# A change to a kernel

A Trainium2 kernel in Tile. Each change is traced through the code before it is run; then its result is given, and at the end why.

## The inputs

From the reference program:

~~~python
D_MODEL = 1024
BATCH = 1
SEQ = 256
DEPTH = 2
N_MIXERS = 2
N_REC_LAYERS = (DEPTH + 1) // 2
N_ATT_LAYERS = DEPTH // 2
EPS = 1e-6
D_RNN = D_MODEL
RG_BLOCKS = 4
RG_BW = D_RNN // RG_BLOCKS
CONV_W = 4
RG_C = 8.0
H_ATT = 16
D_QK = 64
D_V = 64
D_LAT = 128
H_IDX = 8
D_IDX = 64
TOPK_MAX = 256
Q_BLOCK = 128
ATT_SCALE = D_QK ** -0.5
IDX_W_SCALE = (H_IDX ** -0.5) * (D_IDX ** -0.5)
ATT_IN_SPLITS = [H_ATT * D_QK,
                 H_ATT * D_QK + D_LAT,
                 H_ATT * D_QK + D_LAT + H_IDX * D_IDX,
                 H_ATT * D_QK + D_LAT + H_IDX * D_IDX + D_IDX]
ATT_IN_DIM = ATT_IN_SPLITS[-1] + H_IDX
NUM_BUCKETS = 32
MAX_DISTANCE = 128
MAX_EXACT = NUM_BUCKETS // 2
D_FF = 4 * D_MODEL
DEPTH_2 = 1
GRID_W = 64
CTX_LEN = 256
D_BRANCH = D_MODEL // 2
NA_HEAD_DIM = 64
NA_HEADS = D_BRANCH // NA_HEAD_DIM
WIN_ROWS = 8
WIN_COLS = 16
Q_COLS = 16
BAND_COLS = min(Q_COLS + WIN_COLS, GRID_W)
SHORT_CONV_W = 3
CONF_CONV_W = 31
N_BRANCH = 3
NEG_INF = -1e30
def setup_inputs(seed=0):
    out = dict(first_inputs(seed))
    for name, value in second_inputs(seed + 1).items():
        if name != "x":
            out[name + "_2"] = value
    return out
def setup_inputs(seed=0):
    import zlib
    import numpy as np
    out = dict(_drawn_inputs(seed))
    spreads = {}
    factors = {'rec_b_a': 8.0,
     'rec_b_x': 8.0,
     'att_kv_norm_g': 7.488,
     'ctx_2': 2.742,
     'q_norm_g_2': 8.0,
     'k_norm_g_2': 8.0,
     'rpb_2': 52.912,
     'conv_conf_b_2': 8.0,
     'ln_conf_g_2': 5.851,
     'ln_conf_b_2': 25.811}
    for name, (base, spread) in spreads.items():
        noise = np.random.default_rng([zlib.crc32(name.encode()), seed]).standard_normal(out[name].shape)
        drawn = base * np.exp(spread * noise) if base else spread * noise
        out[name] = __import__('jax').numpy.asarray(drawn.astype(out[name].dtype))
    for name, factor in factors.items():
        out[name] = (out[name] * factor).astype(out[name].dtype)
    return out
~~~

## The kernel

This version passes the check below. Parts that the changes do not touch are left out, as marked.

~~~python
import math
from contextlib import ExitStack
import numpy as np
import concourse.bass as bass
import concourse.tile as tile
from concourse import mybir
from concourse._compat import with_exitstack
F32 = mybir.dt.float32
F32R = mybir.dt.float32r
BF = mybir.dt.bfloat16
AF = mybir.ActivationFunctionType
ALU = mybir.AluOpType
AX = mybir.AxisListType
PSUM = bass.MemoryType.PSUM
DRAM = bass.MemoryType.DRAM
BOFF = 3000
P = 128
S = 256
# ... lines 19 to 30 left out
LOWEST = -3e38
# ... lines 32 to 55 left out
def _constants():
    ident = np.eye(P, dtype=np.float32)
# ... lines 58 to 69 left out
    return ident, noncausal, onehot, win[:, ::-1]
# ... lines 71 to 76 left out
def _layout(i):
    i = {k: np.asarray(v) for k, v in i.items()}
    a = {}
    st = np.stack
    ident, noncausal, onehot, win = _constants()
    a["ident"], a["noncausal"], a["onehot"], a["win"] = ident, noncausal, onehot, win
# ... lines 83 to 95 left out
    a["vecs"] = np.concatenate([v[n] for n, _ in VEC_SPEC], axis=1)
# ... lines 97 to 117 left out
    hb = 512
    a["w_qkvz"] = st([_rows(w[:, c * hb:(c + 1) * hb], r * 256, 2) for c in (1, 2, 0, 3) for r in range(4)])
    a["w_cc"] = st([_cols_of(w, c * hb + P * j) for j in range(4) for c in (8, 9)]
                   + [_cols_of(w, 10 * hb + P * j) for j in range(4)])
    a["w_bb"] = st([_cols_of(w, c * hb + P * j) for j in range(4) for c in (5, 6, 4, 7)])
    a["w_gate"] = st([_cols_of(w, 11 * hb + b * D + 256 * jp + P * j)
# ... lines 124 to 135 left out
    return {k: np.ascontiguousarray(x) for k, x in a.items()}
class _Ctx:
    pass
def _tile_stack(ctx, tc, ins, out):
    nc = tc.nc
    K = _Ctx()
# ... lines 142 to 146 left out
    const = ctx.enter_context(tc.tile_pool(name="const", bufs=1))
# ... lines 148 to 156 left out
    def ps(name, tag="ps"):
        return psum.tile([P, 512], F32, name=name, tag=tag)
    xt = [act.tile([P, D], F32, name=f"x{t}") for t in range(2)]
    ident = const.tile([P, P], F32, name="ident")
    vecs = const.tile([P, NV], F32, name="vecs")
    nc.sync.dma_start(xt[0], ins["x"][0])
    nc.scalar.dma_start(ident, ins["ident"])
    nc.sync.dma_start(xt[1], ins["x"][1])
    nc.scalar.dma_start(vecs, ins["vecs"])
    def turned(o, src):
        return nc.tensor.transpose(o, src, ident)
    zero = const.tile([P, S], BF, name="zero")
    nc.vector.memset(zero, 0.0)
    warm_ps = psum.tile([P, 512], F32, name="warm_ps", tag="acc")
    def warm(n):
        for _ in range(n):
# ... lines 173 to 177 left out
    neg_half = const.tile([P, 1], F32, name="neg_half")
# ... lines 179 to 187 left out
    def wt_part(raw, hi, lo, src, sl):
        nc.sync.dma_start(raw[:, sl], src[:, sl])
        a = nc.scalar.activation(hi[:, sl], raw[:, sl], AF.Copy)
        wt.last = (nc.gpsimd if K.pool else nc.vector).tensor_sub(lo[:, sl], raw[:, sl], hi[:, sl].bitcast(F32))
# ... lines 192 to 203 left out
    def prod_a(o, c, xT, nk=KT, k0=0, col=0):
        for k in range(nk):
            mm3(o, [h[:, k0 + k, col * P:(col + 1) * P] for h in c], xT[k], k == 0, k == nk - 1)
# ... lines 207 to 212 left out
    def prod_rows(acc, src, k0, xk, first, last, order, late=False):
        c = [wt(src[k0 + k], 1) for k in range(2)]
        if late:
            for xi in range(2):
                for h, t in order:
                    for k in range(2):
                        for n, w in enumerate(c[k][:2 - xi]):
# ... lines 220 to 248 left out
    def rms_stat(src, scratch_name, power=neg_half, n=D):
        sq = sm.tile([P, D], F32, name="sq", tag="sq", bufs=1)
        s = sm.tile([P, 1], F32, name="ssq")
        nc.scalar.activation(sq[:, :n], src, AF.Square, accum_out=s)
        m = sm.tile([P, 1], F32, name="ms")
        nc.vector.tensor_scalar(m, s, 1.0 / n, EPS, op0=ALU.mult, op1=ALU.add)
# ... lines 255 to 257 left out
    def transposed(src, gname, order, w_next, mid, end):
# ... lines 259 to 262 left out
        def turn(t, half):
            b = banks[t, half] = ps("xT_ps")
            for i in range(4):
                k = 4 * half + i
                m = turned(b[:, i * P:(i + 1) * P], src[t][:, k * P:(k + 1) * P])
                if i == 0:
                    pin(m)
# ... lines 270 to 273 left out
        def highs(t, half):
            for k, sl, hi, lo in parts(t, half):
                pin(nc.scalar.activation(hi, sl, AF.Copy, scale=vec(gname, k)))
        def lows(t, half):
            for k, sl, hi, lo in parts(t, half):
                pin(nc.vector.scalar_tensor_tensor(lo, sl, vec(gname, k), hi.bitcast(F32),
# ... lines 280 to 284 left out
        turn(ta, 0)
        turn(ta, 1)
# ... lines 287 to 293 left out
        turn(tb, 0)
# ... lines 295 to 299 left out
        turn(tb, 1)
# ... lines 301 to 304 left out
    def transposed_first(x, gname, w, pool):
# ... lines 306 to 308 left out
        def mean_square(t):
            sq = sm.tile([P, D], F32, name="sq", tag="sq", bufs=1)
            s = sm.tile([P, 1], F32, name="ssq")
            pin(nc.scalar.activation(sq, x[t], AF.Square, accum_out=s))
            m = sm.tile([P, 1], F32, name="ms")
            pin(nc.vector.tensor_scalar(m, s, 1.0 / D, EPS, op0=ALU.mult, op1=ALU.add))
# ... lines 315 to 317 left out
        def normed(t, r):
            n = pool.tile([P, D], F32, name=f"xn{t}")
            K.normed = pin(nc.vector.tensor_scalar(n, x[t], r, None, op0=ALU.mult)).ins
            src.append(n)
# ... lines 322 to 326 left out
        for pr in range(KT // 2):
            b = ps("xT_ps")
# ... lines 329 to 332 left out
            banks.append(b)
        warm(WARM2)
        for pr, b in enumerate(banks):
            xh = act.tile([P, 2, S], F32R, name=f"xTh{2 * pr}")
            xl = act.tile([P, 2, S], F32R, name=f"xTl{2 * pr}")
            for j in range(2):
                pin(nc.scalar.activation(xh[:, j], b[:, j * S:(j + 1) * S], AF.Copy, scale=vec(gname, 2 * pr + j)))
# ... lines 340 to 344 left out
    def row_bcast(cols, name):
        b = ps("rb_ps")
        for t in range(2):
            m = nc.tensor.matmul(b[:, t * P:(t + 1) * P], cols[t].to_broadcast([P, P]), ident, start=True, stop=True)
# ... lines 349 to 355 left out
    def add_to_x(t, h):
        acc, scale = K.sums
        with tc.high_priority(offset=BOFF):
            sl = xt[t][:, h * 512:(h + 1) * 512]
            if scale is None:
                m = nc.vector.tensor_add(sl, sl, acc[t][h])
            else:
                m = nc.vector.scalar_tensor_tensor(sl, acc[t][h], scale[t], sl, op0=ALU.mult, op1=ALU.add)
            pin(m)
    def accs():
        return [[ps("acc_ps", "acc") for h in range(2)] for t in range(2)]
    def rec_layer():
        with tc.tile_pool(name="rec", bufs=2) as rp, tc.tile_pool(name="rec1", bufs=1) as r1:
            xT, first = transposed_first(xt, "mix0", ins["w_rec_in"][0], r1)
            def gate_constants():
# ... lines 371 to 382 left out
                eng.tensor_scalar(d, y, 2.0, None, op0=ALU.add)
# ... lines 384 to 391 left out
                eng.tensor_scalar(q, s2, 1.0 / 17, 1.0 / 15, op0=ALU.mult, op1=ALU.add)
                for m in (13, 11, 9, 7, 5, 3, 1):
                    eng.tensor_tensor(q, q, s2, op=ALU.mult)
                    eng.tensor_scalar(q, q, 1.0 / m, None, op0=ALU.add)
# ... lines 396 to 399 left out
                eng.tensor_tensor(sp4, q, ng, op=ALU.add)
                sp4n = r1.tile([P, 8], F32, name="sp4n")
                eng.tensor_scalar(sp4n, sp4, -1.0, None, op0=ALU.mult)
                hb = r1.tile([P, 16], F32, name="half_b")
                with tc.issue_after(rms_stat.last.ins):
                    eng.tensor_scalar(hb, vec("ba", 0, 16), 0.5, None, op0=ALU.mult)
                return sp4, sp4n, hb
            st = {}
            def phase1(n):
                b = ps("xr_ps", "ps" if n else "acc")
# ... lines 410 to 424 left out
                for j in range(2):
                    ct = 2 * n + j
                    nc.scalar.activation(xc[:, j], xr[:, j], AF.Identity, scale=vec("cw", 24 + ct),
                                         bias=vec("cb", ct))
                for j in range(2):
                    ct = 2 * n + j
                    for k in range(1, 4):
                        nc.vector.scalar_tensor_tensor(xc[:, j, k:], xr[:, j, :S - k], vec("cw", 8 * (3 - k) + ct),
                                                       xc[:, j, k:], op0=ALU.mult, op1=ALU.add)
                split(xc, hi, lo)
                st[n] = dict(xc=xc, hi=hi, lo=lo)
            def gate_rows(n):
                b = st[n]["g"] = ps("g_ps")
# ... lines 438 to 443 left out
            def phase2(n):
# ... lines 445 to 448 left out
                for m in range(2):
                    b = ps("ri_ps")
                    for j in range(2):
                        prod_a(b[:, j * S:(j + 1) * S], c, xk, nk=2, k0=m * 2, col=j)
                    pb.append(b)
# ... lines 454 to 457 left out
                for j in range(2):
                    ct = 2 * n + j
                    nc.scalar.activation(thr[:, j], pb[0][:, j * S:(j + 1) * S], AF.Tanh, scale=0.5,
                                         bias=hb[:, ct:ct + 1])
                    nc.scalar.activation(thi[:, j], pb[1][:, j * S:(j + 1) * S], AF.Tanh, scale=0.5,
                                         bias=hb[:, 8 + ct:9 + ct])
                    nc.scalar.activation(a[:, j], thr[:, j], AF.Exp, scale=sp4n[:, ct:ct + 1],
                                         bias=sp4n[:, ct:ct + 1])
                    nc.scalar.activation(tt[:, j], thr[:, j], AF.Tanh, scale=sp4[:, ct:ct + 1],
                                         bias=sp4[:, ct:ct + 1])
# ... lines 468 to 472 left out
                st["last"] = nc.vector.scalar_tensor_tensor(v[:, n], asq, 1.0, tt, op0=ALU.add, op1=ALU.mult)
                gx = r1.tile([P, 2, S], F32, name=f"gx{n}")
                nc.vector.scalar_tensor_tensor(gx, thi, 1.0, z["xc"], op0=ALU.add, op1=ALU.mult)
                z.update(a=a, gx=gx, beta=v[:, n])
            def roots():
                for n in range(4):
                    st["root"] = nc.scalar.activation(st["v"][:, n], st["v"][:, n], AF.Sqrt, scale=0.25)
                    behind(st["root"], st["last"])
            yT = {}
            def phase3(n):
# ... lines 483 to 487 left out
                for j in range(2):
                    nc.vector.tensor_tensor_scan(out=hs[:, j], data0=z["a"][:, j], data1=u[:, j], initial=0.0,
                                                 op0=ALU.mult, op1=ALU.add)
# ... lines 491 to 498 left out
            sp4, sp4n, hb = gate_constants()
# ... lines 500 to 507 left out
            for n in range(4):
                with tc.high_priority(offset=0):
# ... lines 510 to 516 left out
    def mlp(l, mt, hook):
# ... lines 518 to 530 left out
        def up_early(xT):
            first.append(ps("up_ps"))
            up_half(xT, [len(first) - 1], range(4))
        xT = transposed(xt, f"mlp{l}", order, lambda: ws.append(wt(w_up[1], KT)), up_early, up_early)
# ... lines 535 to 538 left out
        for t in range(2):
# ... lines 540 to 542 left out
            sc.append(r2)
        acc = accs()
        def up(g):
# ... lines 546 to 551 left out
            if 0 < g < 15:
                b = ps("up_ps")
# ... lines 554 to 558 left out
            for j in range(2):
                b = first[j] if g == 0 else ps("up_ps")
# ... lines 561 to 572 left out
        for g in range(16):
            cur = up(g)
            hook(g)
            if prev is not None and g < 15:
                down(g - 1, prev)
            if g < 15:
                prev = cur
        tail_rows(acc, ins[f"w_down{l}"], [(2 * g, [[m[:, k * S:(k + 1) * S] for m in hT] for k in range(2)])
                                          for g, hT in ((14, prev), (15, cur))])
        K.sums = acc, sc
    def att_layer():
        with tc.tile_pool(name="att", bufs=1) as a1, tc.tile_pool(name="att2", bufs=2) as a2:
            att_body(a1, a2)
    def att_body(a1, a2):
        K.pin = True
        c = [wt(ins["w_att_in"][0], 4)]
        cki = []
        def cki_rows(xT):
            if not cki:
                cki.append(ps("cki_ps"))
            t = len(cki) - 1
            o = cki[0][:, t * S:(t + 1) * S]
            for i in range(2):
                for k in range(KT):
                    xk = xT[k][i][:, t * P:(t + 1) * P]
                    for n, h in enumerate(c[k // 4][:2 - i]):
                        nc.tensor.matmul(o, xk, h[:, k % 4, :], start=i + k + n == 0, stop=i == 1 and k == KT - 1)
            cki.append(t)
        xT = transposed(xt, "mix1", (0, 1), lambda: c.append(wt(ins["w_att_in"][1], 4)), cki_rows, cki_rows)
        wq = [wt(ins["w_att_in"][2 + i], KT) for i in range(2)]
        K.pin = False
        rs = [rms_stat(xt[t], "r") for t in range(2)]
        b = cki[0]
        tz = a1.tile([P, 16, S], F32, name="tz")
        def load_tz(qs, after):
            for q in qs:
# ... lines 609 to 617 stand in the diff
        nc.vector.tensor_scalar(low[:, P:], noncausal, LOWEST, None, op0=ALU.mult)
        wis = []
        rB = row_bcast(rs, "rB")
        rB2 = rB[:, None, :].to_broadcast([P, 2, S])
        cks = []
        for t in range(2):
            v = a1.tile([P, 200], F32, name=f"cki{t}")
            nc.vector.tensor_scalar(v, b[:, t * S:t * S + 200], rs[t], None, op0=ALU.mult)
            rc = rms_stat(v[:, :P], "rc", n=P)
            kk = a2.tile([P, 2, 64], F32, name="ki2")
            nc.vector.tensor_copy(kk, v[:, None, P:P + 64].to_broadcast([P, 2, 64]))
            w = a1.tile([P, 8], F32, name=f"wi{t}")
            nc.vector.tensor_scalar(w, v[:, 192:200], IDX_W_SCALE, None, op0=ALU.mult)
            wis.append(w)
            cn = a2.tile([P, P], F32, name="cn")
            nc.vector.tensor_scalar(cn, v[:, :P], rc, None, op0=ALU.mult)
            cks.append((kk.rearrange("p a b -> p (a b)"), cn))
        K.pin = True
        wq += [wt(ins["w_att_in"][4 + i], KT) for i in range(2)]
        qiT = []
        def qi_pair(j, between=lambda: None):
            b = ps("qi_ps")
            for i in range(2):
                prod_a(b[:, i * S:(i + 1) * S], wq[2 * j + i], xT)
                if i == 0:
                    between()
            q = a1.tile([P, 2, S], F32, name=f"qiT{j}")
# ... lines 645 to 647 left out
        cT_ps = ps("cT_ps")
# ... lines 649 to 655 left out
        kiT = a1.tile([P, S], F32, name="kiT")
        cTh = a1.tile([P, S], F32R, name="cTh")
        cTl = a1.tile([P, S], F32R, name="cTl")
        qw = []
        def next_q():
            K.pool = len(qw) in (2, 3)
            qw.append(wt(ins["w_att_in"][6 + len(qw)], KT))
            K.pool = False
        def turned_c():
            turn_c()
            pin(nc.scalar.activation(kiT, cT_ps[:, S:], AF.Copy))
            pin(nc.scalar.activation(cTh, cT_ps[:, :S], AF.Copy, scale=vec("kvg")))
# ... lines 668 to 673 left out
        kT = []
        def k_part(j):
            b = ps("k_ps")
# ... lines 677 to 679 left out
            k = a1.tile([P, 2, S], F32, name=f"kT{j}")
            nc.scalar.activation(k.rearrange("p a b -> p (a b)"), b, AF.Copy)
            kT.extend([k[:, 0], k[:, 1]])
        vt = [a1.tile([P, D], F32, name=f"v{t}") for t in range(2)]
        def v_part(h):
            for t in range(2):
                b = ps("v_ps")
# ... lines 687 to 691 left out
        msk = []
        def scores(t):
            nk = P * (t + 1)
            sc = [a1.tile([P, nk], F32, name=f"score{t}_{i}") for i in range(2)]
            prev = low[:, S - nk:]
            hb = 512 // nk
            parts = []
            for g in range(8 // hb):
                b = ps("sc_ps")
                par, base = g % 2, (g // 2) * 2 * hb
                hl = [base + par + 2 * j for j in range(hb)]
                o = par * 64
                for j, h in enumerate(hl):
                    nc.tensor.matmul(b[:, j * nk:(j + 1) * nk], qiT[h // 2][o:o + 64, t * P:(t + 1) * P],
                                     kiT[o:o + 64, :nk], start=True, stop=True)
                r = a2.tile([P, 512], F32, name="sc_r")
                rl = nc.scalar.activation(r, b, AF.Relu)
                if t == 0:
                    load_tz((2 * g, 2 * g + 1), rl)
                for j, h in enumerate(hl):
                    pin(nc.vector.scalar_tensor_tensor(sc[0], r[:, j * nk:(j + 1) * nk], wis[t][:, h:h + 1], prev,
                                                       op0=ALU.mult, op1=ALU.add))
                    prev = sc[0]
                yield
            for rd in range(8):
                mx = a2.tile([P, 8], F32, name="top8")
                pin(nc.vector.max(out=mx, in_=sc[rd % 2]))
# ... lines 719 to 725 stand in the diff
            pin(nc.vector.scalar_tensor_tensor(dg, sc[0][:, nk - P:], TAKEN_CUT, noncausal,
                                               op0=ALU.is_gt, op1=ALU.max))
            pin(nc.vector.tensor_scalar(m[:, nk - P:], dg, NEG, None, op0=ALU.mult))
            msk.append(m)
        qT = []
        def q_half(i):
            if i == len(qw):
                next_q()
            if i % 2 == 0:
                q_half.b = ps("q_ps", "acc")
            b = q_half.b
            j = i % 2
            prod_a(b[:, j * S:(j + 1) * S], qw[i], xT)
            if j:
                q = a1.tile([P, 2, S], F32, name=f"qT{i // 2}")
                m = nc.vector.scalar_tensor_tensor(q, b.rearrange("p (j s) -> p j s", j=2), 0.125, rB2,
                                                   op0=ALU.mult, op1=ALU.mult)
                if K.pin:
                    pin(m)
                qT.extend([q[:, 0], q[:, 1]])
        oTh = [a1.tile([P, 4, S], F32R, name=f"oT_hi{hf}") for hf in range(2)]
        oTl = [a1.tile([P, 4, S], F32R, name=f"oT_lo{hf}") for hf in range(2)]
        class Group:
# ... lines 749 to 781 stand in the diff
            pp = ps("pT_ps")
            for j in range(len(hl)):
                for kt in range(t + 1):
                    turned(pp[:, j * nk + kt * P:j * nk + (kt + 1) * P],
                           sl[:, j, kt * P:(kt + 1) * P])
            pT = a2.tile([P, len(hl), nk], F32, name="pT", tag="pT", bufs=3)
            with tc.high_priority(offset=QOFF):
                if it % 2:
                    nc.scalar.activation(pT.rearrange("p a b -> p (a b)"), pp, AF.Copy)
                else:
                    nc.vector.tensor_copy(pT.rearrange("p a b -> p (a b)"), pp)
            return pT
        def weigh(gr, it, sl, hl, pT):
            hf, t = gr.hf, gr.t
            if gr.o is None:
                gr.o = ps("o_ps")
            for j, h in enumerate(hl):
                c = hf * 512 + h * 64
                for kt in range(t + 1):
                    m = nc.tensor.matmul(gr.o[:, h * 64:(h + 1) * 64], pT[:, j, kt * P:(kt + 1) * P],
                                         vt[kt][:, c:c + 64], start=kt == 0, stop=kt == t)
                    if j == 0 and kt == 0:
                        tc.keep_in_program_order(m)
            gr.left -= 1
            if gr.left == 0:
                rd = a2.tile([P, 8], F32, name="rden")
                nc.vector.reciprocal(rd, gr.den)
                ob = a2.tile([P, 8, 64], F32, name="o_sb")
                nc.vector.tensor_mul(ob, gr.o.rearrange("p (h d) -> p h d", h=8),
                                     rd[:, :, None].to_broadcast([P, 8, 64]))
                gr.ob = ob
                done.append(gr)
        done = []
        def finish():
            while done:
                gr = done.pop(0)
                hf, t = gr.hf, gr.t
                oT_ps = ps("oT_ps")
                for j in range(4):
                    m = turned(oT_ps[:, j * P:(j + 1) * P],
                               gr.ob[:, 2 * j:2 * j + 2].rearrange("p h d -> p (h d)"))
                    if j == 0:
                        tc.keep_in_program_order(m)
                split(oT_ps.rearrange("p (j s) -> p j s", j=4), oTh[hf][:, :, t * P:(t + 1) * P],
                      oTl[hf][:, :, t * P:(t + 1) * P])
        accl = []
        oc = {}
        def out_step(g, h, t):
            if not accl:
                accl.append(accs())
            if g not in oc:
                oc[g] = [wt(ins["w_att_o"][2 * g + k], 1) for k in range(2)]
            for k in range(2):
                kk = 2 * (g % 2) + k
                prod_b(accl[0][t][h], oc[g][k], 0, h, [m[g // 2][:, kk] for m in (oTh, oTl)], t,
                       g == 0 and k == 0, g == 3 and k == 1)
        def units(*fs):
            return [lambda f=f, a=a: f(*a) for f, *a in fs]
        def run(steps, n=1):
            for _ in range(n):
                next(steps, None)
        s0, s1 = scores(0), scores(1)
        run(s0, 2)
        next_q()
        for _ in range(4):
            run(s1)
            run(s0)
        q_half(0)
        next_q()
        run(s0)
        run(s1)
        K.pool = True
        uv = wt(ins["w_att_ukv"][1], 1)
        K.pool = False
        run(s0)
        run(s1)
        q_half(1)
        for _ in range(2):
            run(s0)
            run(s1)
        run(s0)
        q_half(2)
        q_half(3)
        v_part(0)
        next_q()
        run(s1, 5)
        K.pin = False
        plan = {1: units((q_half, 4)), 2: units((k_part, 2), (k_part, 3)), 3: units((q_half, 5)),
                4: units((v_part, 1)), 6: units((q_half, 6)), 7: units((q_half, 7))}
        for n in range(4):
            plan[8 + n] = units(*[(out_step, n // 2, n % 2, t) for t in range(2)])
        plan[12] = units(*[(out_step, 2, h, 1) for h in range(2)])
        plan[13] = units((out_step, 3, 0, 1))
        items = []
        for hf, t in ((0, 0), (0, 1), (1, 1), (1, 0)):
# ... lines 877 to 894 stand in the diff
                                       for g in (2, 3) for k in range(2)], 0)
        K.sums = accl[0], None
    def t5_bias_rows(const):
        rb = const.tile([NBKT, 16], F32, name="rel_bias")
        nc.gpsimd.dma_start(rb, ins["rel_bias"])
        oh = const.tile([NBKT, TZW], F32, name="onehot")
        nc.gpsimd.dma_start(oh, ins["onehot"])
        b = ps("t5_ps")
        nc.tensor.matmul(b[:16, :TZW], rb, oh, start=True, stop=True)
        r = const.tile([16, TZW], F32, name="t5_sb")
        nc.vector.tensor_copy(r, b[:16, :TZW])
        rows = dram.tile([16, TZW], F32, name="t5_rows")
        nc.gpsimd.dma_start(rows, r)
        return rows
    ada = {}
    def ada_start():
        cond = vec("cond", 0, 16)
        th = sm.tile([P, 16], F32, name="silu_t", bufs=1)
        behind(nc.scalar.activation(th, cond, AF.Tanh, scale=0.5), wt.last)
        nc.vector.scalar_tensor_tensor(th, th, 1.0, cond, op0=ALU.add, op1=ALU.mult)
        nc.vector.tensor_scalar(th, th, 0.5, None, op0=ALU.mult)
        ada.update(sc=th, ad=const.tile([P, 16, 2], F32, name="ada"))
    def ada_steps(pool):
        rows = []
        yield
        for n in range(2):
            c = pool.tile([P, D], F32, name=f"ada_c{n}", bufs=1)
            behind(nc.gpsimd.dma_start(c, ins["crow"][n].to_broadcast([P, D])), K.last)
            th = pool.tile([P, D], F32, name="ada_t", bufs=1)
            behind(nc.scalar.activation(th, c, AF.Tanh, scale=0.5), K.last)
            nc.vector.scalar_tensor_tensor(c, th, 1.0, c, op0=ALU.add, op1=ALU.mult)
            rows.append(c)
        yield
        dot = pool.tile([P, 16, 2], F32, name="ada_dot", bufs=1)
        for j in range(16):
            raw = raw_tile(ins["w_adaT"][j])
            for n in range(2):
                with tc.high_priority(offset=-DOT):
                    nc.vector.tensor_tensor_reduce(out=th, in0=raw, in1=rows[n], op0=ALU.mult, op1=ALU.add,
                                                   scale=1.0, scalar=0.0, accum_out=dot[:, j, n:n + 1])
            if j < 15:
                yield
        nc.vector.scalar_tensor_tensor(ada["ad"], dot, 0.5, vec("bada", 0, 16)[:, :, None].to_broadcast([P, 16, 2]),
                                       op0=ALU.mult, op1=ALU.add)
        yield
    def gate_steps(b1):
# ... lines 941 to 944 left out
        for k in range(KT):
            yield
            nc.vector.scalar_tensor_tensor(acc, raw_tile(ins["w_adag"][k]), ada["sc"][:, 2 * k:2 * k + 1], acc,
                                           op0=ALU.mult, op1=ALU.add)
    def ada_vectors():
        ad = ada["ad"]
        mod = []
        for n in range(2):
            g = const.tile([P, 8], F32, name=f"mod_g{n}")
            nc.vector.scalar_tensor_tensor(g, ad[:, 8:16, n], 1.0, vec("ng", 0, 8), op0=ALU.add, op1=ALU.mult)
            sh = const.tile([P, 8], F32, name=f"mod_s{n}")
            nc.vector.tensor_copy(sh, ad[:, 0:8, n])
            mod.append((g, sh))
        return mod
    def modulated(src, mod, tiles, scratch):
        out_t = []
        for _ in modulated_steps(src, mod, tiles, scratch, out_t):
            pass
        return out_t
    def modulated_steps(src, mod, tiles, scratch, out_t):
        g, sh = mod
        for pr in range(KT // 2):
            b = ps("mT_ps")
# ... lines 968 to 973 left out
            for j in range(2):
                k = 2 * pr + j
                nc.scalar.activation(f[:, j], b[:, j * S:(j + 1) * S], AF.Identity, scale=g[:, k:k + 1],
                                     bias=sh[:, k:k + 1])
# ... lines 978 to 981 left out
    def block2_early(b1, b2, early):
        mod = ada_vectors()
        fgB = b1.tile([P, D], F32, name="fg_row", tag="yT_hi2")
        behind(nc.sync.dma_start(fgB, ins["fgrow"].to_broadcast([P, D])), K.last)
# ... lines 986 to 990 left out
        for rl in range(2):
            behind(nc.sync.dma_start(nb[rl * 64:(rl + 1) * 64, :8 * NBH],
                                     bass.AP(tensor=rp.tensor, offset=rp.offset + 241 + rl * 64,
                                             ap=[[1, 64], [960, 8], [1, NBH]])), K.last)
        nc.vector.memset(nb[:, 8 * NBH:], 0.0)
        for q in range(4):
            sl = nb[:, q * 768:(q + 1) * 768].rearrange("p (a b) -> p a b", b=64)
            nc.vector.tensor_tensor(sl, sl, win[:, None, :].to_broadcast([P, 12, 64]), op=ALU.add)
        def nb_ap(t, h):
            o = h * NBH + 2 * t * 64
            a = nb[:, o:o + S]
            return bass.AP(tensor=a.tensor, offset=a.offset + S - 1,
# ... lines 1003 to 1005 left out
        for t in range(2):
# ... lines 1007 to 1010 left out
            cx.append(c)
        def shared(i, dt, name):
            return b1.tile([P, 2, S], dt, name=name, tag=f"sh{i}")
        hcT = []
        early.append((hcT, nb_ap, win, fgB, shared, mod))
# ... lines 1016 to 1018 left out
    def block2(b1, b2, early):
# ... lines 1020 to 1024 left out
        def banks(tag):
            return [ps("pj_ps", tag) for t in range(2)]
# ... lines 1027 to 1031 left out
        def square(src, s):
            sq = sm.tile([P, D], F32, name="sq", tag="sq", bufs=1)
            pin(nc.scalar.activation(sq, src, AF.Square, accum_out=s))
        def norm_steps(t):
# ... lines 1036 to 1045 left out
            pin(nc.vector.tensor_scalar(m, s[0], 1.0 / D, EPS, op0=ALU.mult, op1=ALU.add))
# ... lines 1047 to 1051 left out
            pin(nc.vector.tensor_scalar(m, m, 1.0 / D, EPS, op0=ALU.mult, op1=ALU.add))
# ... lines 1053 to 1058 left out
            K.cx.append((xm, xs, r0))
            yield
        def turn_mod(t):
            g, sh = mod[0]
            xm = K.cx[t][0]
            for half in range(2):
                b = ps("mT_ps")
# ... lines 1066 to 1071 left out
                for i in range(4):
                    k = 4 * half + i
                    pin(nc.scalar.activation(f[:, i], b[:, i * P:(i + 1) * P], AF.Identity, scale=g[:, k:k + 1],
                                             bias=sh[:, k:k + 1]))
# ... lines 1076 to 1081 left out
        kctx = banks("ps")
        K.pin = True
        n0, n1 = norm_steps(0), norm_steps(1)
        def ctx_rows(r):
            kw.append(wt(ins["w_qkvz"][r], 2))
# ... lines 1087 to 1103 left out
        cw.append(wt(ins["w_cc"][1], KT))
        K.pin = False
        for t, (xm, xs, r0) in enumerate(K.cx):
            nc.vector.tensor_scalar(xt[t], xs, r0, None, op0=ALU.mult)
        def half_tanh_mul(src, name):
            th = b2.tile(list(src.shape), F32, name=name, tag="s1", bufs=6)
            nc.scalar.activation(th, src, AF.Tanh, scale=0.5)
            nc.vector.scalar_tensor_tensor(th, th, 1.0, src, op0=ALU.add, op1=ALU.mult)
            return th
        def pair(src, i, ws=None):
            b = ps("z_ps", "acc")
            if ws is None:
# ... lines 1116 to 1124 left out
        hw = const.tile([P, 124], F32, name="half_ccw")
        with tc.issue_after(K.normed):
            nc.vector.tensor_scalar(hw, vec("ccw", 0, 124), 0.5, None, op0=ALU.mult)
        ones = const.tile([P, P], F32, name="ones")
        nc.vector.memset(ones, 1.0 / 512)
        half = const.tile([P, P], F32, name="half")
        nc.vector.memset(half, 0.5)
        qgs = const.tile([P, 1], F32, name="qgs")
        with tc.issue_after(K.normed):
            nc.vector.tensor_scalar(qgs, vec("qg"), 0.125, None, op0=ALU.mult)
        def head_stat(b):
# ... lines 1136 to 1139 left out
            nc.vector.tensor_scalar(s, s, 1.0 / 64, EPS, op0=ALU.mult, op1=ALU.add)
            r = b2.tile([P, 8], F32, name="hn_r")
            nc.gpsimd.tensor_tensor(r, s, neg_half.to_broadcast([P, 8]), op=ALU.pow)
            return b, r
        def head_scale(br, dst, t, gcol):
            b, r = br
            n = b2.tile([P, 8, 64], F32, name="hn_n", tag="s2", bufs=8)
            with tc.issue_after(wt.last.ins):
                nc.vector.tensor_mul(n, b.rearrange("p (h d) -> p h d", h=8), r[:, :, None].to_broadcast([P, 8, 64]))
# ... lines 1149 to 1151 left out
        for j in range(4):
# ... lines 1153 to 1157 left out
            nc.scalar.activation(th, b[:, S:], AF.Tanh, scale=0.5)
            nc.vector.scalar_tensor_tensor(u[:, 15:15 + S], th, 1.0, b[:, :S], op0=ALU.add, op1=ALU.mult)
            cu.append(u)
# ... lines 1161 to 1166 left out
        def conv_steps():
            for j in range(4):
                u = cu[j]
                a = b1.tile([P, S], F32, name=f"cc_a{j}")
                yield nc.vector.tensor_scalar(a, u[:, :S], hw[:, j:j + 1], vec("ccb", j), op0=ALU.mult, op1=ALU.add)
                for k in range(1, 31):
                    t = nc.vector.scalar_tensor_tensor(a, u[:, k:k + S], hw[:, 4 * k + j:4 * k + j + 1], a,
                                                       op0=ALU.mult, op1=ALU.add)
                    if k == 30:
                        cc.append(a)
                    yield t
        conv = conv_steps()
        def taps_on(n, after):
            for i in range(n):
                t = next(conv, None)
                if t is not None:
                    behind(t, after)
        def head_T(n, dst, t, gcol):
            tp = ps("hn_ps")
            for j in range(4):
                turned(tp[:, j * P:(j + 1) * P], n[:, 2 * j:2 * j + 2].rearrange("p h d -> p (h d)"))
            nc.scalar.activation(dst[:, :, t * P:(t + 1) * P], tp.rearrange("p (j s) -> p j s", j=4), AF.Copy,
                                 scale=gcol)
        kT = b1.tile([P, 4, S], F32, name="na_kT")
        qT = b1.tile([P, 4, S], F32, name="na_qT")
# ... lines 1192 to 1195 left out
        ns += [head_scale(stats[t], kT, t, vec("kg")) for t in range(2)]
        bk = [banks("acc"), banks("ps")]
# ... lines 1198 to 1204 left out
        for s in (0, 1):
            for t in range(2):
                v = b1.tile([P, 512], F32, name=f"na_v{s}{t}")
                nc.scalar.activation(v, bk[s][t], AF.Copy)
                vv.append(v)
# ... lines 1210 to 1214 left out
        ns = [head_scale(stats[t], qT, t, qgs) for t in range(2)]
        csz = []
        for i in range(2):
# ... lines 1218 to 1220 left out
            nc.scalar.activation(thf, b, AF.Tanh, scale=0.5)
            nc.vector.scalar_tensor_tensor(thf, thf, 1.0, b, op0=ALU.add, op1=ALU.mult)
# ... lines 1223 to 1226 left out
        def na_soft(t, h):
            if h == 0:
                dens.append(b2.tile([P, 8], F32, name="na_den"))
            o, pr = 64 * (h % 2), h // 2
            b = ps("na_l")
            q = qT[o:o + 64, pr, t * P:(t + 1) * P]
            nc.tensor.matmul(b[:, :S], q, kT[o:o + 64, pr], start=True, stop=True)
            nc.tensor.matmul(b[:, S:], q, kcT[o:o + 64, pr], start=True, stop=True)
            mx = b2.tile([P, 1], F32, name="na_mx")
            s = b2.tile([P, 512], F32, name="na_s", tag="s2", bufs=8)
            nc.vector.tensor_tensor_reduce(out=s.rearrange("p (a b) -> p a b", a=2),
                                           in0=b.rearrange("p (a b) -> p a b", a=2), in1=nb_ap(t, h),
                                           op0=ALU.add, op1=ALU.max, scale=1.0, scalar=LOWEST, accum_out=mx)
            nm = b2.tile([P, 1], F32, name="na_nm")
            nc.vector.tensor_scalar(nm, mx, -1.0, None, op0=ALU.mult)
            na_soft.last = nc.scalar.activation(s, s, AF.Exp, bias=nm, accum_out=dens[t][:, h:h + 1])
            return s
        def na_turn(s, h):
            pp = ps("na_pT")
            for kt in range(4):
                turned(pp[:, kt * P:(kt + 1) * P], s[:, kt * P:(kt + 1) * P])
            pT = b2.tile([P, 4, P], F32, name="na_p", tag="s2", bufs=8)
            pf = pT.rearrange("p a b -> p (a b)")
# ... lines 1250 to 1253 left out
            return pT
        def na_weigh(t, h, pT):
            if h == 0:
                ops.append(ps("na_o"))
            o_ps = ops[t]
            for kt in range(4):
                m = nc.tensor.matmul(o_ps[:, h * 64:(h + 1) * 64], pT[:, kt], vv[kt][:, h * 64:(h + 1) * 64],
# ... lines 1261 to 1263 left out
            if h == 7:
# ... lines 1265 to 1267 left out
                nc.vector.tensor_mul(ob, o_ps.rearrange("p (h d) -> p h d", h=8),
                                     rd[:, :, None].to_broadcast([P, 8, 64]))
                obs.append(ob)
        by = {}
        def bb_first(j):
# ... lines 1273 to 1281 left out
            for k in range(1, 3):
                nc.vector.scalar_tensor_tensor(y, u[:, k:k + S], vec("csw", 4 * k + j), y, op0=ALU.mult, op1=ALU.add)
# ... lines 1284 to 1292 left out
        def na_z():
# ... lines 1294 to 1296 left out
            for t in range(2):
                th = b2.tile([P, 512], F32, name="na_z", tag="s2", bufs=8)
                nc.scalar.activation(th, bk[0][t], AF.Tanh, scale=0.5)
                nc.vector.scalar_tensor_tensor(th, th, 1.0, bk[0][t], op0=ALU.add, op1=ALU.mult)
                zz.append(th)
        gts = []
        def gate_pair(i):
# ... lines 1304 to 1307 left out
            nc.scalar.activation(th.rearrange("p a b -> p (a b)"), b, AF.Tanh, scale=0.5)
            gts.append(th)
# ... lines 1310 to 1313 left out
        items = [(t, h) for t in range(2) for h in range(8)]
        pend = None
        for t, h in items:
            s = na_soft(t, h)
            if pend is not None:
                pT = na_turn(pend[2], pend[1])
                if fill:
                    fill.pop(0)()
                na_weigh(*pend[:2], pT)
                taps_on(5, na_soft.last)
            pend = (t, h, s)
        na_weigh(*pend[:2], na_turn(pend[2], pend[1]))
        for f in fill:
            f()
        for _ in conv:
            pass
        for t in range(2):
            obf = obs[t].rearrange("p h d -> p (h d)")
            nc.vector.scalar_tensor_tensor(obf, obf, 0.5, zz[t], op0=ALU.mult, op1=ALU.mult)
            tp = ps("na_oT")
# ... lines 1334 to 1338 left out
        for h in range(2):
            b = ps("gate_ps")
            nc.tensor.matmul(b, half, ada["gate"][:, h * 512:(h + 1) * 512], start=True, stop=True)
            nc.scalar.activation(gate[:, h * 512:(h + 1) * 512], b, AF.Copy)
        b = ps("mu_ps")
        for j in range(4):
            nc.tensor.matmul(b[:, :S], ones, cc[j], start=j == 0, stop=j == 3)
        bv = ps("var_ps")
# ... lines 1347 to 1355 left out
        nc.vector.tensor_scalar(va, va, EPS, None, op0=ALU.add)
        rs = sm.tile([P, 2], F32, name="ln_r")
        nc.gpsimd.tensor_tensor(rs, va, neg_half.to_broadcast([P, 2]), op=ALU.pow)
        rB = row_bcast([rs[:, 0:1], rs[:, 1:2]], "rB")
        hl = const.tile([P, 8], F32, name="half_ln")
        with tc.issue_after(K.normed):
            nc.vector.tensor_scalar(hl, vec("lng", 0, 8), 0.5, None, op0=ALU.mult)
        for j in range(4):
            nc.vector.tensor_mul(cc[j], cc[j], rB)
            th = b2.tile([P, S], F32, name="cc_th", tag="s1", bufs=6)
            nc.scalar.activation(th, cc[j], AF.Tanh, scale=hl[:, j:j + 1], bias=hl[:, 4 + j:5 + j])
            nc.vector.tensor_scalar(cc[j], cc[j], vec("lng", j), vec("lnb", j), op0=ALU.mult, op1=ALU.add)
            nc.vector.scalar_tensor_tensor(th, th, 1.0, cc[j], op0=ALU.add, op1=ALU.mult)
# ... lines 1369 to 1373 left out
        for hf in range(2):
            ms = [b1.tile([P, 2, S], F32, name=f"m{jp}", tag=("na_v10", "na_v11", "na_v00", "na_v01")[2 * hf + jp]) for jp in range(2)]
            for br in range(3):
                for jp in range(2):
                    c = wt(ins["w_bout"][2 * (3 * hf + br) + jp], 4)
                    b = ps("mg_ps")
                    for j in range(2):
                        for k in range(4):
                            col = j * P
                            mm3(b[:, j * S:(j + 1) * S], [h[:, k, col:col + P] for h in c],
                                [h[:, k] for h in yTs[br]], k == 0, k == 3)
                    g = gts[3 * (2 * hf + jp) + br]
                    bv = b.rearrange("p (a b) -> p a b", a=2)
                    dst = ms[jp] if br == 0 else g
                    nc.vector.scalar_tensor_tensor(dst, g, 1.0, bv, op0=ALU.add, op1=ALU.mult)
                    if br:
                        nc.vector.tensor_add(ms[jp], ms[jp], g)
            for jp in range(2):
                hi, lo = xtile(2 * hf + jp)
                split(ms[jp], hi, lo)
                prod_rows(acc, ins["w_o"], 2 * (2 * hf + jp), [[m[:, k] for m in (hi, lo)] for k in range(2)],
                          hf == 0 and jp == 0, hf == 1 and jp == 1, HT)
        for h in range(2):
            for t in range(2):
                sl = slice(h * 512, (h + 1) * 512)
                f = b2.tile([P, 512], F32, name="fin", tag="s2", bufs=8)
# ... lines 1400 to 1407 stand in the diff
        def hook0(g):
            if g == 0:
                K.steps = ada_steps(mp)
            if g == 2:
                K.t5_rows = t5_bias_rows(mp)
                K.noncausal = const.tile([P, P], F32, name="noncausal")
                behind(nc.gpsimd.dma_start(K.noncausal, ins["noncausal"]), K.last)
            next(K.steps, None)
            if g in (5, 8, 11):
                next(K.steps, None)
        mlp(0, lambda name, dt: mp.tile([P, 2 * S], dt, name=name), hook0)
    att_layer()
    with tc.tile_pool(name="blk", bufs=1) as b1, tc.tile_pool(name="blk2", bufs=2) as b2:
        early = []
        def hook1(g):
            if g == 3:
                K.gen = block2_early(b1, b2, early)
                K.gsteps = gate_steps(b1)
            if g >= 3:
                next(K.gen, None)
            if g >= 6:
                next(K.gsteps, None)
        mlp(1, lambda name, dt: b2.tile([P, 2 * S], dt, name=name, tag="s2", bufs=8), hook1)
        block2(b1, b2, early[0])
@with_exitstack
def kernel_body(ctx: ExitStack, tc: tile.TileContext, ins, out):
    _tile_stack(ctx, tc, ins, out)
def kernel(**inputs):
# ... lines 1436 to 1439 left out
    for name, a in _layout(inputs).items():
# ... lines 1441 to 1448 left out
~~~

## The check

Each version is built for the chip and then run in the instruction-level simulator with its race detector on. The run must end, and the outputs must be finite and agree with the reference within bounds. A version can fail by a data race, a semaphore race, a deadlock, NaN or inf, wrong values, a read of memory that it has not written, or a refusal by the build. The simulator fills memory that was never written with NaN and refuses most reads of bytes that still belong to an earlier tile. Tile gives a tile its slot at its first write; tiles of one tag take their slots in the order in which the code first writes them, while other ready work may be reordered; a deadlock over slots is found when the kernel is built. The race detector takes semaphore waits and drains, with what follows from them, as order. Queue order serves between TensorE's matmuls and transposes, except in the row-tile case below; on another engine it does not order a compute instruction's write after an earlier compute instruction's read, whatever the distance. It also counts as data races, when nothing orders them, two engines on one PSUM bank and 32-partition quadrant, reads included; two matmuls from different row tiles of one tiling mode into one bank and quadrant; and two Pool instructions in which different Q7 cores both read or both write the same 16 partitions, the cores being counted from each operand's start partition. A wait on an engine's compute instruction covers its earlier compute instructions. Most reads of SBUF or PSUM bytes last written under another tensor's name are refused, padding included.

## Change 1, to the kernel above

~~~diff
--- before.py
+++ after.py
@@ -609,9 +609,6 @@
                 behind(nc.gpsimd.dma_start(tz[:, 4 * q:4 * q + 4],
                                            bass.AP(tensor=K.t5_rows.tensor, offset=K.t5_rows.offset + 1 + 4 * q * TZW,
                                                    ap=[[1, P], [TZW, 4], [1, S]])), after)
-        def tz_rev(h, nk):
-            a = tz[:, h, :nk]
-            return bass.AP(tensor=a.tensor, offset=a.offset + nk - 1, ap=[a.ap[0], [-1, nk]])
         noncausal = K.noncausal
         low = a1.tile([P, S], F32, name="low")
         nc.vector.memset(low[:, :P], 0.0)
@@ -719,7 +716,7 @@
                 pin(nc.vector.match_replace(out=sc[(rd + 1) % 2], in_to_replace=mx, in_values=sc[rd % 2],
                                             imm_value=TAKEN))
                 yield
-            m = a1.tile([P, nk], BF, name=f"msk{t}")
+            m = a1.tile([P, nk], F32, name=f"msk{t}")
             if t:
                 pin(nc.vector.tensor_scalar(m[:, :P], sc[0][:, :P], TAKEN_CUT, NEG, op0=ALU.is_gt, op1=ALU.mult))
             dg = a2.tile([P, P], F32, name="dg")
@@ -749,33 +746,41 @@
             def __init__(self, hf, t):
                 self.hf, self.t, self.o, self.left = hf, t, None, None
                 self.den = a2.tile([P, 8], F32, name="den")
-        def soft(gr, it):
+        def soft(gr, it0):
             hf, t = gr.hf, gr.t
             nk = P * (t + 1)
             hb = 512 // nk
-            par, base = it % 2, (it // 2) * 2 * hb
-            hl = [base + par + 2 * j for j in range(hb)]
-            o = 64 * par
-            b = ps("l_ps")
-            mx = a2.tile([P, 4], F32, name="l_mx", bufs=4)
-            sl = a2.tile([P, hb, nk], F32, name="l_s", tag="l_s", bufs=3)
-            for j, h in enumerate(hl):
-                hp = 4 * hf + h // 2
-                r = b[:, j * nk:(j + 1) * nk]
-                nc.tensor.matmul(r, identb, msk[t], start=True, stop=False)
-                nc.tensor.matmul(r, qT[hp][o:o + 64, t * P:(t + 1) * P], kT[hp][o:o + 64, :nk],
-                                 start=False, stop=True)
-            for j, h in enumerate(hl):
-                r = b[:, j * nk:(j + 1) * nk]
-                nc.vector.tensor_tensor_reduce(out=sl[:, j], in0=r, in1=tz_rev(8 * hf + h, nk),
-                                               op0=ALU.add, op1=ALU.max, scale=1.0, scalar=LOWEST,
-                                               accum_out=mx[:, j:j + 1])
-            nm = a2.tile([P, 4], F32, name="l_nm", bufs=4)
-            nc.vector.tensor_scalar(nm[:, :hb], mx[:, :hb], -1.0, None, op0=ALU.mult)
-            for j, h in enumerate(hl):
-                nc.scalar.activation(sl[:, j], sl[:, j], AF.Exp, bias=nm[:, j:j + 1],
-                                     accum_out=gr.den[:, h:h + 1])
-            return sl, hl
+            base = it0 * hb
+            got = []
+            for par in range(2):
+                mb = a2.tile([P, hb, nk], F32, name="l_mb", tag="l_mb", bufs=4)
+                a = tz[:, 8 * hf + base + par, :nk]
+                nc.gpsimd.tensor_tensor(mb, bass.AP(tensor=a.tensor, offset=a.offset + nk - 1,
+                                                    ap=[a.ap[0], [2 * S, hb], [-1, nk]]),
+                                        msk[t][:, None, :].to_broadcast([P, hb, nk]), op=ALU.add)
+                got.append((ps("l_ps"), mb, [base + par + 2 * j for j in range(hb)]))
+            for j in range(hb):
+                for par in range(2):
+                    o = 64 * par
+                    b, _, hl = got[par]
+                    hp = 4 * hf + hl[j] // 2
+                    nc.tensor.matmul(b[:, j * nk:(j + 1) * nk], qT[hp][o:o + 64, t * P:(t + 1) * P],
+                                     kT[hp][o:o + 64, :nk], start=True, stop=True)
+            outs = []
+            for b, mb, hl in got:
+                mx = a2.tile([P, 4], F32, name="l_mx", bufs=4)
+                sl = a2.tile([P, hb, nk], F32, name="l_s", tag="l_s", bufs=4)
+                for j, h in enumerate(hl):
+                    nc.vector.tensor_tensor_reduce(out=sl[:, j], in0=b[:, j * nk:(j + 1) * nk], in1=mb[:, j],
+                                                   op0=ALU.add, op1=ALU.max, scale=1.0, scalar=LOWEST,
+                                                   accum_out=mx[:, j:j + 1])
+                nm = a2.tile([P, 4], F32, name="l_nm", bufs=4)
+                nc.vector.tensor_scalar(nm[:, :hb], mx[:, :hb], -1.0, None, op0=ALU.mult)
+                for j, h in enumerate(hl):
+                    nc.scalar.activation(sl[:, j], sl[:, j], AF.Exp, bias=nm[:, j:j + 1],
+                                         accum_out=gr.den[:, h:h + 1])
+                outs.append((sl, hl))
+            return outs
         def turn(gr, it, sl, hl):
             t = gr.t
             nk = P * (t + 1)
@@ -877,18 +882,20 @@
             gr = Group(hf, t)
             gr.left = 4 if t else 2
             items += [(gr, it) for it in range(gr.left)]
-        pend = None
-        for n in range(14):
-            cur = None
+        pend, nxt = [], 0
+        for n in range(0, 14, 2):
+            cur = []
             if n < 12:
-                cur = (*items[n], *soft(*items[n]))
-            if pend is not None:
-                pT = turn(*pend)
-            for f in plan.get(n, ()):
-                f()
-            finish()
-            if pend is not None:
-                weigh(*pend, pT)
+                gr, it = items[n]
+                cur = [(gr, it + i, *sh) for i, sh in enumerate(soft(gr, it))]
+            for i in range(2):
+                if pend:
+                    pT = turn(*pend[i])
+                for f in plan.get(n + i, ()):
+                    f()
+                finish()
+                if pend:
+                    weigh(*pend[i], pT)
             pend = cur
         out_step(3, 1, 1)
         K.tail = tail_chunks(accl[0], [(oc[g][k], [m[1][:, 2 * (g % 2) + k] for m in (oTh, oTl)])
@@ -1400,8 +1407,6 @@
                 nc.vector.tensor_mul(f, acc[t][h], gate[:, sl])
                 nc.vector.tensor_add(f, f, xt[t][:, sl])
                 nc.sync.dma_start(out[0, t * P:(t + 1) * P, sl], f)
-    identb = const.tile([P, P], BF, name="identb")
-    nc.vector.tensor_copy(identb, ident)
     rec_layer()
     with tc.tile_pool(name="mlp0", bufs=2) as mp:
         ada_start()
~~~

### Trace

1. Hunks in order.
 - `tz_rev` is deleted.
 - `msk{t}` goes from BF to F32, in a1, shapes [P,128] and [P,256].
 - `soft` now handles two items at once. It makes two `l_mb` tiles (new tag, bufs=4) with a Pool add of `tz` and `msk`, two `l_ps` banks (tag "ps"), one QK matmul per head, and two `l_s` tiles (bufs 3 to 4). The mask matmul through `identb` is gone.
 - The main loop steps by 2: `soft` for a pair first, then two inner trips of turn, plan, finish, weigh.
 - `identb` and its copy are removed.

2. Are names removed while still used? The printed uses of `identb` and `tz_rev` were in the old `soft`, which is replaced. Nothing printed still calls them.

3. Do the heads agree? Old: `base = (it // 2) * 2 * hb`. New: `base = it0 * hb`, with it0 even.
 - t=0: hb=4, it0=0, base 0; heads 0,2,4,6 and 1,3,5,7.
 - t=1: hb=2, it0=0 gives 0,2 and 1,3; it0=2 gives base 4, heads 4,6 and 5,7.
 These equal the old lists for items it0 and it0+1. `enumerate(soft(gr, it))` labels them it and it+1, so they match.

4. Is the `tz` access in bounds? `tz` is [P,16,S]. The offset is head*S + nk-1, with steps 2*S over hb and -1 over nk. For hf=1, t=1, base 4, par 1: heads 13 and 15, elements 255 down to 0 of each row. This stays inside 16*S, and the partitions come from dim 0 only.

5. Is the Pool add legal? `mb`, `tz` and `msk` are all SBUF F32, and no operand is PSUM, which the Trainium skill's PSUM page forbids to GpSimd. Each core reads its own 16 partitions, and `msk` and `mb` are whole-tile operands starting at partition 0. The DVE reduce then takes one PSUM input `b` and one SBUF input `mb`, within the limit of one PSUM tensor input.

6. Is the mask arithmetic kept? Old: PSUM held mask + QK, then DVE added tz. New: tz + mask on Pool, then DVE adds QK. Masked entries stay at about NEG either way; unmasked entries add 0. Each matmul now has `start=True, stop=True` on its own columns and nothing accumulates there, so a clear of the bank's bits by the next matmul harms nothing.

7. Row tiles: par 0 uses partitions 0-63 and par 1 uses 64-127. Do two row tiles write one bank? `got[par]` has its own `ps("l_ps")`, so the two parities go to two banks. Different banks do not collide.

8. Slots.
 - `l_s`: pend holds two and cur writes two, 4 in all; the next pair takes slots whose `turn` came earlier in the code.
 - `l_mb`: each is read in the same `soft`.
 - `den` (a2, two slots): group (1,1) writes first at n=6, after group (0,0) was normalised in n=2; group (1,0) writes at n=10, after (0,1) was normalised in n=6.
 - "ps" banks: `transposed_first` keeps four banks in its list before the copies, so there appear to be four. A live `o_ps` plus two `l_ps` leaves one for transients, each of which is read by work written right after it. No cycle appears.

9. Space: `l_mb` adds 8 KiB, `l_s` 2 KiB and `msk` 768 bytes, while `identb` gives back 256. The pool totals cannot be formed from the printed lines.

10. Is what `soft` needs ready? n=6 uses hp 4,5: `q_half(5)` is in plan[3], run in n=2, and the k parts are in plan[2]. n=8 uses hp 6,7: `q_half(7)` is in plan[7], the second inner trip of n=6. Both precede. `v_part(1)` in plan[4] precedes the first weigh of hf=1 in n=8.

11. Does the new loop still finish a group before the plan consumes it? Items: (0,0) = 0,1; (0,1) = 2..5; (1,1) = 6..9; (1,0) = 10,11. In the old loop item n was weighed in trip n+1. Group (0,1) completed in trip 6, `finish()` turned it in trip 7, and plan[8] came after. New loop, by hand:
 - n=0: soft 0,1; pend is empty.
 - n=2: index 2 weighs item 0; index 3 weighs item 1, so (0,0) joins `done`.
 - n=4: index 4 finishes (0,0), writing `oTh[0][:, :, 0:128]`, then weighs 2; index 5 weighs 3.
 - n=6: index 6 weighs 4. Index 7 runs plan[7], calls `finish()` with `done` empty, then weighs 5; only now does `gr.left` reach 0 and (0,1) join `done`.
 - n=8, i=0: `turn(*pend[0])`, then `for f in plan.get(n + i, ())`, and only after it `finish()`.

12. What is plan[8]? `units(*[(out_step, n // 2, n % 2, t) for t in range(2)])` with n=0 gives out_step(0,0,0) and out_step(0,0,1). The second passes `[m[g // 2][:, kk] for m in (oTh, oTl)]` with g=0 and t=1, that is `oTh[0]`, kk=0 and 1, query block t=1. That block is columns 128..255, written only by `split(..., oTh[hf][:, :, t * P:(t + 1) * P], ...)` in `finish` for (0,1). That call comes after the plan in the same trip. The body of `prod_b` is left out, but it receives t, and the result for token block 1 needs those columns.

13. Could something else fill those bytes? `oTh = [a1.tile([P, 4, S], F32R, ...)]` has no memset, and the only printed writer is `finish`. Tile tracks dependencies in program order, so the later split is ordered after this read, as a write after a read; it cannot be moved ahead of it. The matmul of out_step(0,0,1) therefore reads columns never written under this name: NaN fill or an earlier tile's bytes.

14. The same slip recurs. Group (1,1), items 6..9, is weighed at indices 8..11 and joins `done` at the end of index 11. plan[12] = out_step(2, h, 1) runs at index 12 before `finish()`, reading `oTh[1]`, which at that point has had no write at all, since (1,0) is finished later still. plan[9] to plan[11] follow the finish of index 8 and are good. plan[13] = out_step(3,0,1) follows the finish of index 12 and is good.

15. Weighing: the arithmetic, operands and slots of the new `soft` hold up, apart from the unsummed space. The two-step loop delays completion of t=1 groups by one trip while the plan stays where it was, so plan[8] and plan[12] read `oTh`/`oTl` before their writer. This holds on every schedule. The forecast is a read of memory not yet written; NaN in the output would be its consequence if the read were let through.

Verdict before the run: it reads memory that it has not written, or goes out of bounds (chance of passing: 4 in 100).

### Result

The version read memory that it had not written, or went out of bounds.

~~~text
RuntimeError: Attempt to read data for sbuf tensor oT_hi0_3402 (id: 559) accessed memory that's potentially conflicting with
  - xc0_249 (line 422, id: 36)
~~~

## Trying a fix

Steps 11 to 14 found it: `oT_hi0_3402` is `oTh[0]`, read by plan[8] over bytes of `xc0_249` (line 422, left out). `finish()` must precede the plan. Step 14 errs on (1,0): weighed at index 13, it is never finished, so `tail_chunks` needs one more call.

~~~diff
--- before.py
+++ after.py
@@ -892,10 +892,11 @@
                 if pend:
                     pT = turn(*pend[i])
+                finish()
                 for f in plan.get(n + i, ()):
                     f()
-                finish()
                 if pend:
                     weigh(*pend[i], pT)
             pend = cur
+        finish()
         out_step(3, 1, 1)
         K.tail = tail_chunks(accl[0], [(oc[g][k], [m[1][:, 2 * (g % 2) + k] for m in (oTh, oTl)])
~~~

Index 8 now turns group (0,1) before plan[8], index 12 turns (1,1) before plan[12], and the call after the loop writes (1,0) before the tail reads it. No tile is added, and the failing version was already built, so space should hold. The remaining risks are the changed order of "ps" slots, with `oT_ps` now ahead of the plan, and a race that the read hid. Both look small. Chance of passing: 86 in 100.

The patched version passed the check.

The run confirms that with both edits no read of unwritten bytes remains in the simulator, and the space and slots hold; the patched version was not run on a chip. It tested the two edits only together, so neither is proven alone. The try's "No tile is added" is false: the call after the loop makes one more `oT_ps` tile, which shares the slots of the tag "ps" and so asks for no new space. The patch cures the fault and keeps the pairing. It gives up the plan's place between `turn` and `finish()`. That `tail_chunks` reads (1,0)'s columns rests on its left-out body.

## Why change 1 failed

The check refuses most reads of bytes that still belong to an earlier tile. The message does not name the reading instruction; the likely one is `out_step(0, 0, 1)`. The order comes from the code.

Before the change item 5 was weighed at trip 6 and its group (0,1) turned by `finish()` in trip 7, which protected `plan[8]`. Group (1,0) was complete at trip 12 and turned in trip 13, before the tail. The new loop moves each group's last item one index later and adds no flush at the end, so the last group needs one after the loop. A chip would multiply stale bytes into the output projection (not run).

The trace in hindsight. The forecast of the trace was right. Steps 11 to 13 decided it. The result settles what the read met: an earlier tile's bytes, not NaN fill. So the consequence that step 15 gives, NaN in the output, does not follow for this read: let through, it would have used stale values.

Step 14 is false in "since (1,0) is finished later still": no later call is printed, so columns 0 to 127 of `oTh[1]` are never written. Step 15 names only "t=1 groups" as delayed; the t=0 groups end one index later too, and that delay is what leaves (1,0) unfinished.

The second fault named, `plan[12]` before (1,1) is turned, is real by the code (not run alone) and absent from the patched version.

The bank count in step 8 was a guess; the size of the `prod_b` read in step 12 rested on left-out lines.

To carry over. When a change moves the trip in which a software-pipelined loop completes its items, recount at which index each group completes and is flushed, against every scheduled consumer, and check that the last group is flushed before its reader, whether in the loop or after it.
